# A change to a kernel

A Trainium2 kernel in raw Bass. Each change is traced through the code before it is run; then its result is given, and at the end why.

## The inputs

From the reference program:

~~~python
D_MODEL = 1024
BATCH = 1
SEQ = 1024
DEPTH = 2
N_A = DEPTH // 2
N_B = DEPTH - N_A
HEAD_DIM = 64
N_MAIN_HEADS = 12
D_MAIN = N_MAIN_HEADS * HEAD_DIM
N_MEM_HEADS = 4
D_MEMH = N_MEM_HEADS * HEAD_DIM
D_MIX = D_MAIN + D_MEMH
MEM_LEN = 256
D_DECAY_LORA = 64
D_AAA_LORA = 64
D_GATE_LORA = 160
D_SHIFT = 3 * D_MAIN + D_DECAY_LORA + D_AAA_LORA + D_GATE_LORA
D_IN_A = D_SHIFT + D_MEMH
D_IN_B = 2 * D_MAIN + D_MEMH
D_KV = 2 * D_MAIN + N_MAIN_HEADS
D_FF = 256 * (-(-8 * D_MODEL // (3 * 256)))
BLOCK_Q = 128
RMS_EPS = 1e-6
GN_EPS = 64e-5
ATTN_SCALE = HEAD_DIM ** -0.5
NEG_INF = -1e30
kernel_name = "rwkv7_fox_yoco_memory_hybrid"
_drawn_inputs = setup_inputs
def setup_inputs(seed: int = 0) -> dict:
    key = jax.random.key(seed)
    ks = iter(jax.random.split(key, 40))
    f32 = jnp.float32
    def nrm(shape, scale):
        return jax.random.normal(next(ks), shape, f32) * scale
    def gain(shape):
        return 1.0 + nrm(shape, 0.02)
    d = D_MODEL
    return {
        "x": nrm((BATCH, SEQ, d), 1.0),
        "mem": nrm((BATCH, MEM_LEN, d), 1.0),
        "mix_norm": gain((DEPTH, d)),
        "w_out": nrm((DEPTH, D_MIX, d), 0.5 * D_MIX ** -0.5),
        "mem_norm": gain((DEPTH, d)),
        "w_mem_kv": nrm((DEPTH, d, 2 * D_MEMH), d ** -0.5),
        "mem_q_gain": gain((DEPTH, HEAD_DIM)),
        "mem_k_gain": gain((DEPTH, HEAD_DIM)),
        "ffn_norm": gain((DEPTH, d)),
        "w_gate_up": nrm((DEPTH, d, 2 * D_FF), d ** -0.5),
        "w_down": nrm((DEPTH, D_FF, d), 0.5 * D_FF ** -0.5),
        "a_w_in": nrm((N_A, d, D_IN_A), d ** -0.5),
        "a_mu": jax.random.uniform(next(ks), (N_A, D_SHIFT), f32),
        "a_w0": nrm((N_A, D_MAIN), 0.5),
        "a_w_up": nrm((N_A, D_DECAY_LORA, D_MAIN), 0.1),
        "a_a0": nrm((N_A, D_MAIN), 0.5),
        "a_a_up": nrm((N_A, D_AAA_LORA, D_MAIN), 0.5 * D_AAA_LORA ** -0.5),
        "a_g_up": nrm((N_A, D_GATE_LORA, D_MAIN), D_GATE_LORA ** -0.5),
        "a_k_k": 0.85 + nrm((N_A, D_MAIN), 0.05),
        "a_k_a": 1.0 + nrm((N_A, D_MAIN), 0.05),
        "a_r_k": nrm((N_A, N_MAIN_HEADS, HEAD_DIM), 0.1),
        "a_lnx_g": gain((N_A, D_MAIN)),
        "a_lnx_b": nrm((N_A, D_MAIN), 0.02),
        "kv_norm": gain((d,)),
        "w_kv": nrm((d, D_KV), d ** -0.5),
        "b_f": 2.0 + nrm((N_MAIN_HEADS,), 0.5),
        "k_gain": gain((HEAD_DIM,)),
        "b_w_in": nrm((N_B, d, D_IN_B), d ** -0.5),
        "b_q_gain": gain((N_B, HEAD_DIM)),
    }
def setup_inputs(seed=0):
    import zlib
    import numpy as np
    out = dict(_drawn_inputs(seed))
    spreads = {}
    factors = {'mix_norm': 5.516,
     'mem_norm': 27.988,
     'mem_q_gain': 27.265,
     'mem_k_gain': 28.731,
     'ffn_norm': 20.93,
     'a_k_k': 64.0,
     'a_k_a': 3.89,
     'a_lnx_g': 64.0,
     'a_lnx_b': 64.0,
     'kv_norm': 50.464,
     'k_gain': 155.452,
     'b_q_gain': 51.049,
     'a_w0': 2.811,
     'a_w_up': 3.545,
     'b_f': 9.479}
    for name, (base, spread) in spreads.items():
        noise = np.random.default_rng([zlib.crc32(name.encode()), seed]).standard_normal(out[name].shape)
        drawn = base * np.exp(spread * noise) if base else spread * noise
        out[name] = __import__('jax').numpy.asarray(drawn.astype(out[name].dtype))
    for name, factor in factors.items():
        out[name] = (out[name] * factor).astype(out[name].dtype)
    return out
~~~

## The kernel

This version passes the check below. Parts that the changes do not touch are left out, as marked.

~~~python
from contextlib import ExitStack
from collections import namedtuple
import math
import numpy as np
import concourse.bass as bass
from concourse import mybir
ALU = mybir.AluOpType
ACT = mybir.ActivationFunctionType
F32 = mybir.dt.float32
F32R = mybir.dt.float32r
AX_X = mybir.AxisListType.X
P = 128
D = 1024
KT = D // P
T = 1024
TT = T // P
HALF = 512
M = 256
HD = 64
D_MAIN = 768
PAIRS = D_MAIN // P
MEM_PAIRS = 2
D_FF = 2816
# ... lines 24 to 26 left out
C = 64
# ... lines 28 to 30 left out
SCALE = HD ** -0.5
# ... lines 32 to 34 left out
PROJ_PAIRS = ([(("keys", c), ("vt", PAIRS + c)) for c in range(PAIRS)] + [(("head", 0), ("head", 1))]
              + [(("head", 2 + i), ("gate", PAIRS + i)) for i in range(2)] + [(("head", 12), ("head", 13))]
              + [(("head", 4 + i), ("gate", PAIRS + 2 + i)) for i in range(2)] + [(("gate", 10), ("gate", 11))])
# ... lines 38 to 40 left out
def shape_constants():
    i = np.arange(P)
    r, c = i[:, None], i[None, :]
    same = (r // C) == (c // C)
    same64 = np.arange(P)[:, None] % C
    col64 = np.arange(C)[None, :]
# ... lines 47 to 52 stand in the diff
        "upto": same64 <= col64,
        "pair0": (same64 == col64 + 1) & (same64 % 2 == 1),
    }
    for l in range(LEVELS + 1):
        b = 1 << l
        cols[f"join{l}"] = ((col64 // b) % 2 == 1) & ((same64 // b) == (col64 // b) - 1)
    out = {k: v.astype(np.float32) for k, v in cols.items()}
    out["future"] = np.where(c > r, np.float32(1e30), np.float32(0))
    out["heads"] = np.stack([(i < HD), (i >= HD)], 1).astype(np.float32)
    out["rms_eps"] = np.full((P, 1), RMS_EPS, np.float32)
    out["ones"] = np.ones((P, 1), np.float32)
    out["minus_half"] = np.full((P, 16), -0.5, np.float32)
    place, at = {}, 0
# ... lines 66 to 68 left out
    return np.concatenate(list(out.values()), 1), place
class Program:
# ... lines 71 to 74 left out
        self.ctx = ExitStack()
# ... lines 76 to 79 left out
    def phase_begins(self, name):
# ... lines 81 to 84 left out
        self.sums = self.sem("sums")
        self.root = self.sem("root")
# ... lines 87 to 108 left out
    def sb(self, ctx, name, shape, dt=F32, side="left"):
        return ctx.enter_context(self.nc.sbuf_tensor(name, shape, dt, side=side))
    def strip(self, w, row0, tiles, col0, cols=P):
        return (w[row0:row0 + tiles * P, col0:col0 + cols].rearrange("(k p) c -> p k c", p=P), tiles, cols)
    def list_units(self):
# ... lines 114 to 117 left out
        self.pairs = 0
# ... lines 119 to 146 left out
        for l in range(2):
# ... lines 148 to 158 left out
            for f in range(FT):
                gate, up = (self.strip(i["w_gate_up"][l], 0, KT, o + f * P) for o in (0, D_FF))
# ... lines 161 to 184 left out
    def load_strip(self, sp, s):
        src, tiles, cols, _ = self.strips[s]
        if s >= RAW:
            sp.wait_ge(self.w_lo, self.strips[s - RAW][3])
        sp.dma_start(self.raw[:, s % RAW, 0:tiles, 0:cols], src).then_inc(self.w_raw[s % RAW], 16)
# ... lines 190 to 199 left out
    def gain_half(self, act, s, half):
        _, tiles, cols, _ = self.strips[s]
# ... lines 202 to 209 left out
        for half in range(2):
# ... lines 211 to 266 left out
        bank = self.ps
        mm = None
        tiles = sum(unit.sizes)
# ... lines 270 to 297 left out
    def halves(self, hi, lo, width=T):
        n = min(width, HALF)
        return lambda which, k, part: (hi, lo)[which][:, k, part * n:(part + 1) * n]
    def product(self, pe, j, bank, block, start, stop):
        pe.wait_ge(self.w_lo, j + 1)
        r = j % RING
        for k in range(HK):
            for a, w in enumerate((self.whi, self.wlo)):
                for h in (self.bh, self.bl)[:2 - a]:
                    mm = self.nc.tensor.matmul(self.ps[:, bank, :], w[:, r, k, :], h[:, block, k, :],
                                               start=(start and k == 0 and a == 0 and h is self.bh),
                                               stop=(stop and k == HK - 1 and a == 1), skip_group_check=True)
        mm.then_inc(self.block_done, 1)
    def build(self):
        nc, ctx = self.nc, self.ctx
        with ctx:
            ins = self.ins
# ... lines 315 to 321 stand in the diff
            self.u_dram = dram("u_dram", (23, P, T))
            self.kv_dram = dram("kv_dram", (13, P, T))
            self.memk_dram = dram("memk_dram", (4, P, M))
            self.memv_dram = dram("memv_dram", (4, P, M))
            self.c_dram = dram("c_dram", (12, T))
            self.act_dram = dram("act_dram", (FT, P, T))
# ... lines 328 to 369 left out
    def const(self, name):
        a, b = self.place[name]
        return self.k[:, a:b]
    def mask_ht(self, name):
        return self.const(name).rearrange("p (a b c) -> p a b c", a=1, b=1).broadcast_to([P, 2, 2, C])
    def phase_load(self):
        nc, ins, ps = self.nc, self.ins, self.ps
        with ExitStack() as scope:
# ... lines 378 to 404 left out
            loads.append((at, 1, slice(0, 32), ins["a_mu"][0][20 * P:D_SHIFT].rearrange("(n p) -> n p", p=32)))
            mu_last = at
            at += 1
            for name, ap in (("mem_q_gain0", ins["mem_q_gain"][0]), ("mem_q_gain1", ins["mem_q_gain"][1]),
# ... lines 409 to 411 left out
                for h in range(2):
                    loads.append((at, 1, slice(h * HD, (h + 1) * HD), ap.rearrange("(n p) -> n p", p=HD)))
                at += 1
            self.place_params["b_f"] = at
            loads.append((at, 1, slice(0, 12), ins["b_f"].rearrange("(n p) -> n p", p=12)))
            at += 1
            rows = at
            assert rows <= P
            self.place_params["one_minus_mu"] = at
# ... lines 421 to 427 stand in the diff
            def _(sp):
                for t in range(TT):
# ... lines 430 to 435 left out
            def _(act):
                act.dma_start(self.k[:], ins["consts"]).then_inc(consts_in, 16)
                act.wait_ge(stage_zero, 1)
                for row, n, cols, src in loads[1::2]:
                    act.dma_start(stage[row:row + n, cols], src).then_inc(rows_in, 16)
# ... lines 441 to 463 left out
            def _(pe):
# ... lines 465 to 476 left out
                nc.tensor.transpose(ps[:, 4, 0:rows], stage[0:rows, :], self.const("ident")[0:rows, 0:rows]).then_inc(params_turned, 1)
            @block.gpsimd
            def _(pool):
                pool.wait_ge(stage_zero, 1)
                for row, n, cols, src in loads[0::2]:
                    pool.dma_start(stage[row:row + n, cols], src).then_inc(self.params_in, 16)
# ... lines 483 to 489 left out
    def norm_act(self, act, gain, sq):
        for k in range(KT):
            self.nc.scalar.activation(self.hh[:, k, :], self.X[:, k, :], ACT.Copy, scale=self.param(gain, k)).then_inc(self.h_hi, 1)
        for k in range(KT):
            if k >= 2:
                act.wait_ge(self.added, max(k - 2, 1))
            self.nc.scalar.activation(sq[:, k % 2, :], self.X[:, k, :], ACT.Square).then_inc(self.squared, 1)
        act.wait_ge(self.sums, 1)
        self.nc.scalar.activation(sq[:, 0, :], self.bank2(3), ACT.Sqrt, scale=1.0 / D, bias=self.const("rms_eps")).then_inc(self.root, 1)
    def norm_dve(self, dve, gain, sq, rms):
        nc, ps = self.nc, self.ps
# ... lines 501 to 504 left out
        for k in range(1, KT):
# ... lines 506 to 508 left out
            nc.vector.tensor_tensor(rms[:], sq[:, 0, :] if k == 1 else rms[:], sq[:, k % 2, :], ALU.add).then_inc(self.added, 1)
        dve.wait_ge(self.root, 1)
        nc.vector.reciprocal(rms[:], sq[:, 0, :]).then_inc(self.rms_out, 1)
        dve.wait_ge(self.rms_out, 1)
    def norm_before(self, pe, i, rms):
        def before(k):
            if i == 0:
                pe.wait_ge(self.h_lo, k + 1)
            elif k == 0:
# ... lines 518 to 521 left out
                mm.then_inc(self.sums, 1)
        return before if i in (0, 2) else None
# ... lines 524 to 541 left out
    def norm_work(self, ctx, name, rms=None):
        return dict(sq=self.sb(ctx, f"sq_{name}", [P, 2, T]),
                    rms=rms or self.sb(ctx, f"rms_{name}", [P, T]), scaled=self.sb(ctx, f"scaled_{name}", [P, 2, T]),
                    evac=self.sb(ctx, f"evac_{name}", [P, 3, T]))
    def norm_and_gemm(self, block, name, plan, work, gain):
        nc, ps = self.nc, self.ps
        sq, rms, scaled, evac = (work[n] for n in ("sq", "rms", "scaled", "evac"))
# ... lines 549 to 559 left out
        ahead, sums_least, runs_set = sem("ahead"), sem("sums_least"), sem("runs_set")
# ... lines 561 to 566 left out
        head_sq, head_sums, head_root, head_rn, head_out = (sem("head_" + m) for m in ("sq", "sums", "root", "rn", "out"))
        gate_in, soft = sem("gate_in"), sem("soft")
        mem_sq, mem_sums, mem_ms, mem_rn, mem_bc, mem_hi, mem_lo, mem_out = (
            sem("mem_" + m) for m in ("sq", "sums", "ms", "rn", "bc", "hi", "lo", "out"))
        kinds = [kind for kind, _ in plan]
        before = lambda i, kind: kinds[:i].count(kind)
# ... lines 573 to 576 left out
        def head_gain(i):
            kind, c = plan[i]
            if kind == "keys":
                return self.param("k_gain")
            if kind == "memk":
                return self.param(f"mem_k_gain{c[0]}")
            if has_mem:
                return self.param("mem_q_gain0")
            return self.param("b_q_gain" if c < PAIRS else "mem_q_gain1")
# ... lines 586 to 613 left out
        def first_products(pe, i, k):
            mmul = nc.tensor.matmul
            if (i, k) == (n - 3, 0):
                pe.wait_ge(head_root, len(heads))
# ... lines 618 to 622 left out
            elif (i, k) == (n - 3, 3):
                pe.wait_ge(sums_least, 1)
                pe.wait_ge(f["lora_ready"], 1)
                pe.wait_ge(ahead, 3 * 16)
                for j in range(2):
                    mmul(ps[:, 6 + j, :], self.X[0:HD, 6, 0:P], lora[0:HD, at_half(j)], start=True, stop=True).then_inc(f["z_mm"], 1)
            elif (i, k) in ((n - 3, 6), (n - 2, 4)):
# ... lines 630 to 632 left out
                for j in range(2):
                    if not p:
                        pe.wait_ge(f["z_act"], j + 1)
                    mmul(ps[:, 6 + j, :], self.X[HD:P, 6, p * P:(p + 1) * P], lora[HD:P, at_half(j)], start=True, stop=True).then_inc(f["a_mm"], 1)
# ... lines 637 to 646 left out
            elif (i, k) == (n - 1, 0):
                pe.wait_ge(f["rk_done"], 1)
                for j in range(2):
                    pe.wait_ge(f["a_act"], j + 3)
                    mmul(ps[:, 6 + j, :], self.const("pairsum"), tmp[:, at_half(j)], start=True, stop=True).then_inc(f["rk_sum"], 1)
        def first_activations(act, i):
            activate = nc.scalar.activation
            if i == n - 5:
                landed(act, 18)
                activate(lora[0:HD, :], lora[0:HD, :], ACT.Tanh).then_inc(f["lora_ready"], 1)
# ... lines 657 to 659 left out
                act.wait_ge(ahead, 3 * 16)
                activate(tmp, rates[:, 1, :], ACT.Square, scale=self.param("a_k_k", 1)).then_inc(f["kk_sq"], 1)
            elif i == n - 4:
                for j in range(2):
                    act.wait_ge(f["z_mm"], j + 1)
                    activate(cum[:, at_half(j)], ps[:, 6 + j, :], ACT.Sigmoid, bias=self.param("a_w0", 0)).then_inc(f["z_act"], 1)
                act.wait_ge(mem_lo, 2)
                for j in range(2):
                    act.wait_ge(f["a_mm"], j + 1)
                    activate(a0[:, at_half(j)], ps[:, 6 + j, :], ACT.Sigmoid, bias=self.param("a_a0", 0)).then_inc(f["a_act"], 1)
            elif i == n - 3:
# ... lines 671 to 677 left out
                activate(tmp, a0, ACT.Identity, scale=self.param("a_k_a", 0), bias=self.param("one_minus_k_a", 0)).then_inc(f["rate_done"], 1)
                activate(self.X[:, 6, D_MAIN:D_MAIN + 16], chunks(dec)[:, :, C - 1], ACT.Copy).then_inc(f["decay_kept"], 1)
                for j in range(2):
                    act.wait_ge(f["a_mm"], j + 3)
                    activate(rates[:, 1, at_half(j)], ps[:, 6 + j, :], ACT.Sigmoid, bias=self.param("a_a0", 1)).then_inc(f["a_act"], 1)
# ... lines 683 to 719 left out
        def _(sp):
# ... lines 721 to 723 left out
            for i in range(n + 2):
# ... lines 725 to 731 left out
                if kinds[i] in ("vt", "gate"):
                    sp.wait_ge(act_formed, before(i, kinds[i]) + 1)
                elif kinds[i] == "shift":
                    sp.wait_ge(formed, before(i, "shift") + 1)
                elif i in heads:
                    sp.wait_ge(head_out, heads.index(i) + 1)
# ... lines 738 to 741 left out
                if has_mem and i == n - 6:
                    for row, weights in ((0, "a_w_up"), (HD, "a_a_up")):
                        sp.dma_start(self.X[row:row + HD, 6, 0:D_MAIN], self.ins[weights][0]).then_inc(ahead, 16)
                    landed(sp, 7)
                    sp.wait_ge(mem_lo, 2)
                    sp.dma_start(self.rates[:, 1, :], self.u_dram[7]).then_inc(ahead, 16)
                dst, src = target(i)
                sp.dma_start(dst, src).then_inc(stored[i % 3], 16)
            if has_mem:
                sp.wait_ge(ahead, 3 * 16)
# ... lines 752 to 756 left out
        def _(pool):
            for j in range(split_from, split_to):
                if has_mem and j == self.first_block(s0 + MEM_SUM + 5):
                    pool.wait_ge(mem_ms, 1)
                    nc.gpsimd.tensor_tensor(self.mem_small[:, 2, :], self.mem_small[:, 1, :], self.const("minus_half")[:, 0:2], ALU.pow).then_inc(mem_rn, 1)
                self.split_block(pool, j)
            if has_mem:
                pool.wait_ge(sums_least, 1)
                for p in range(2):
                    nc.gpsimd.tensor_tensor(small[:, 32 + 16 * p:48 + 16 * p], small[:, 16 * p:16 * p + 16], self.const("minus_half"), ALU.pow).then_inc(f["kk_rn"], 1)
        @block.scalar
        def _(act):
            link = self.linker(act, soft)
            self.norm_act(act, gain, sq)
            for i, (kind, c) in enumerate(plan[:taken]):
                if i in mem_prep:
                    l = mem_prep[i]
                    if l == 0:
                        act.wait_ge(self.rms_out, 1)
                        for b in range(2):
                            nc.scalar.activation(sq[:, b, :], self.mem_t[:, 4 * b:4 * b + 4, :].rearrange("p k m -> p (k m)"), ACT.Square).then_inc(mem_sq, 1)
# ... lines 778 to 791 left out
                if i in heads:
# ... lines 793 to 798 left out
                    if j >= 2:
                        act.wait_ge(head_out, j - 1)
                    nc.scalar.activation(sq[:, j % 2, 0:w], evac[:, i % 3, 0:w], ACT.Square).then_inc(head_sq, 1)
                for v in turned_after(i):
                    act.wait_ge(v_turned, before(v, "vt") + 1)
# ... lines 804 to 806 left out
                if i in heads:
                    act.wait_ge(head_sums, j + 1)
                    nc.scalar.activation(sq[:, j % 2, 0:w], self.bank2(3)[:, 0:w], ACT.Sqrt, scale=1.0 / HD,
                                         bias=self.const("rms_eps")).then_inc(head_root, 1)
                if kind == "f":
# ... lines 812 to 814 left out
                    nc.scalar.activation(sq[0:12, 0, :], sq[0:12, 0, :], ACT.Ln, bias=1.0).then_inc(soft, 1)
# ... lines 816 to 818 left out
        def _(dve):
# ... lines 820 to 823 left out
            for i, (kind, c) in enumerate(plan[:taken]):
# ... lines 825 to 843 left out
                if kind == "shift":
# ... lines 845 to 849 left out
                    nc.vector.scalar_tensor_tensor(
                        out=out[:, 1:T], in0=scaled[:, j % 2, 0:T - 1], scalar=mu, in1=out[:, 1:T], op0=ALU.mult, op1=ALU.add).then_inc(formed, 1)
# ... lines 852 to 863 left out
                elif kind == "f":
                    nc.vector.tensor_tensor(sq[0:12, 1, :], u[0:12, :], rms[0:12, :], ALU.mult).then_inc(gate_in, 1)
                    dve.wait_ge(gate_in, 1)
                    nc.vector.tensor_scalar(sq[0:12, 1, :], sq[0:12, 1, :], self.param("b_f")[0:12, :], None, ALU.add).then_inc(gate_in, 1)
# ... lines 868 to 875 left out
                if i in heads:
                    j, w = heads.index(i), M if kind == "memk" else T
                    dve.wait_ge(head_root, j + 1)
                    nc.vector.reciprocal(sq[:, j % 2, 0:w], sq[:, j % 2, 0:w]).then_inc(head_rn, 1)
                    dve.wait_ge(head_rn, j + 1)
                    nc.vector.scalar_tensor_tensor(out=out[:, 0:w], in0=out[:, 0:w], scalar=head_gain(i), in1=sq[:, j % 2, 0:w],
                                                   op0=ALU.mult, op1=ALU.mult).then_inc(head_out, 1)
# ... lines 883 to 885 left out
        def _(pe):
            def head_sum(i):
                j, w = heads.index(i), M if kinds[i] == "memk" else T
                pe.wait_ge(head_sq, j + 1)
                pe.wait_ge(head_root, j)
                if turned_before(i + 1):
                    pe.wait_ge(act_formed, turned_before(i + 1))
                for at in range(0, w, HALF):
                    mm = nc.tensor.matmul(ps[:, 6 + at // HALF, 0:min(HALF, w)], self.const("pairsum"), sq[:, j % 2, at:min(at + HALF, w)], start=True, stop=True)
                mm.then_inc(head_sums, 1)
            def before_k(i):
                norm = self.norm_before(pe, i, rms)
                def before(k):
# ... lines 899 to 905 left out
            for i, (kind, c) in enumerate(plan):
# ... lines 907 to 915 left out
                for v in turned_after(i):
# ... lines 917 to 919 left out
                    pe.wait_ge(head_root, sum(1 for h in heads if h + 1 <= i))
# ... lines 921 to 931 left out
                if i == MEM_SPREAD:
                    pe.wait_ge(mem_rn, 1)
                    for t in range(2):
                        mm = nc.tensor.matmul(ps[:, 6, t * P:(t + 1) * P], self.mem_small[:, 2, t:t + 1].broadcast_to([P, P]),
                                              self.const("ident"), start=True, stop=True)
# ... lines 937 to 940 left out
    def phase_project(self):
        nc, ps, X, st, bh, bl, tokens = self.nc, self.ps, self.X, self.st, self.bh, self.bl, self.tokens
        u0, end = self.first["proj"], self.first["out1"]
        N = len(PROJ_PAIRS)
# ... lines 945 to 947 left out
        H1, H2 = slice(0, HALF), slice(HALF, T)
        T2, T1, T3, T4 = X[:, HK:KT, H2], X[:, 0:HK, H2], X[:, 0:HK, H1], X[:, HK:KT, H1]
# ... lines 950 to 955 stand in the diff
        two = lambda x: x.rearrange("p (a c) -> p a c", a=2)
        first = lambda p: self.first_block(u0 + p)
        pairs = [None] + PROJ_PAIRS
        pair_holds = lambda p, kind, c: (kind, c) in pairs[p]
        heads = [(p, i) for p in range(1, N + 1) for i in range(2) if pairs[p][i][0] in ("keys", "head")]
        heads_of = lambda p: [j for j, (q, _) in enumerate(heads) if q == p]
        values = [p for p in range(1, N + 1) if pairs[p][1][0] == "vt"]
        gates = [(p, i) for p in range(1, N + 1) for i in range(2) if pairs[p][i][0] == "gate"]
        scalings = [(p, i) for p in range(1, N + 1) for i in range(2)]
        scale_no = lambda p, i: scalings.index((p, i)) + 1
        head_gain = lambda kind, c: self.param("k_gain" if kind == "keys" else "b_q_gain" if c < PAIRS else "mem_q_gain1")
        with ExitStack() as ctx:
            self.phase_begins("proj")
            sg = self.sem
            t_formed, t_hi, t_lo = sg("t_formed"), sg("t_hi"), sg("t_lo")
# ... lines 971 to 977 stand in the diff
            block = ctx.enter_context(nc.Block())
            @block.sync
            def _(sp):
                def store(p, i):
                    kind, c = pairs[p][i]
                    if kind in ("keys", "head"):
                        sp.wait_ge(head_out, heads.index((p, i)) + 1)
                    elif kind == "vt":
                        sp.wait_ge(v_out, values.index(p) + 1)
# ... lines 987 to 990 left out
                def first_operands():
                    sp.wait_ge(f_stored, 16)
                    wanted = [max(p for p in range(1, N + 1) if pair_holds(p, kind, c)) for kind, c in
                              (("keys", 0), ("vt", PAIRS), ("head", 0), ("gate", PAIRS))]
# ... lines 995 to 1029 left out
            def _(act):
# ... lines 1031 to 1037 left out
                def square_head(j):
                    p, i = heads[j]
                    act.wait_ge(scaled, scale_no(p, i))
                    if j >= 2:
                        act.wait_ge(head_out, j - 1)
# ... lines 1043 to 1049 stand in the diff
                def snap(p, i, part, bank):
                    copy(out(p, i)[:, part, :], ps[:, bank, :]).then_inc(snapped, 1)
                copy(bh[:, 1:6:4, HK - 1, :], two(X[:, KT - 1, :])).then_inc(self.h_hi, 1)
# ... lines 1053 to 1056 left out
                act.wait_ge(self.sums, 1)
                nc.scalar.activation(tokens[:, 0, :], ps[:, 6, 0:TT], ACT.Sqrt, scale=1.0 / D, bias=self.const("rms_eps")).then_inc(self.root, 1)
# ... lines 1059 to 1063 left out
                self.cast_block(act, first(1) + 6)
                act.wait_ge(rms_spread, 1)
                act.wait_ge(t_lo, 4)
                copy(rms, ps[:, 6:8, :]).then_inc(rms_kept, 1)
                for p in range(1, N + 1):
                    j, b = first(p), base(p)
                    before, own = heads_of(p - 1), heads_of(p)
                    kinds = [kind for kind, _ in pairs[p - 1]] if p > 1 else []
                    def ahead(i):
                        if p < N:
                            self.cast_block(act, j + 7 + i)
                    def gain_part(i):
                        if p + 2 <= N:
                            self.gain_half(act, self.units[u0 + p + 2].strips[i // 2], i % 2)
                    act.wait_ge(self.block_done, j + 1)
                    if p <= 2:
                        act.wait_ge(t_lo, 2)
                    else:
                        act.wait_ge(stored[p % 2][0], 16 * ((p - 1) // 2))
                    snap(p, 0, 0, b)
                    ahead(0)
                    if before:
                        root_head(before[0])
                    if len(before) == 2:
                        square_head(before[1])
                    ahead(1)
                    gain_part(0)
                    act.wait_ge(self.block_done, j + 3)
                    snap(p, 0, 1, b)
                    ahead(2)
                    gain_part(1)
                    act.wait_ge(self.block_done, j + 4)
                    if p <= 2:
                        act.wait_ge(t_lo, 1)
                    else:
                        act.wait_ge(stored[p % 2][1], 16 * ((p - 1) // 2))
# ... lines 1100 to 1113 stand in the diff
                        act.wait_ge(f_in, 2)
                        nc.scalar.activation(f_soft, two(f_log), ACT.Abs).then_inc(f_part, 1)
                        act.wait_ge(f_part, 1)
                        nc.scalar.activation(f_soft, f_soft, ACT.Exp, scale=-1.0).then_inc(f_part, 1)
                    if p == 2:
                        act.wait_ge(f_part, 2)
                        nc.scalar.activation(f_soft, f_soft, ACT.Ln, bias=1.0).then_inc(f_part, 1)
                    if own:
                        square_head(own[0])
                    if p == N:
                        open_gate(N, 0)
                    act.wait_ge(self.block_done, j + 7)
                    snap(p, 1, 0, b)
                    ahead(6)
                open_gate(N, 1)
            @block.vector
            def _(dve):
                tt = nc.vector.tensor_tensor
                def sum_rest(n):
                    dve.wait_ge(t_hi, (2, 1, 3, 4)[n])
                    b, x = sums_of[n]
                    tt(bl[:, b, :, :], x, bh[:, b, :, :].bitcast(F32), ALU.subtract).then_inc(t_lo, 1)
# ... lines 1136 to 1141 left out
                def scale(p, i):
                    if i == 0:
                        dve.wait_ge(summed, 3 * p)
                    else:
                        dve.wait_ge(snapped, 4 * p)
# ... lines 1147 to 1158 stand in the diff
                dve.wait_ge(self.squared, 1)
                tt(acc, acc, square, ALU.add).then_inc(self.added, 1)
                self.early_sums(dve, u0 + 1)
# ... lines 1162 to 1167 left out
                dve.wait_ge(self.root, 1)
                nc.vector.reciprocal(tokens[:, 1, :], tokens[:, 0, :]).then_inc(self.rms_out, 1)
# ... lines 1170 to 1175 left out
                tt(two(f_log), ps[0:12, 0:2, :], rms[0:12], ALU.mult).then_inc(f_in, 1)
                dve.wait_ge(f_in, 1)
                nc.vector.tensor_scalar(f_log, f_log, self.param("b_f")[0:12, :], None, ALU.add).then_inc(f_in, 1)
# ... lines 1179 to 1201 stand in the diff
                        nc.vector.scalar_tensor_tensor(out=two(f_log), in0=two(f_log), scalar=0.0, in1=f_soft,
                                                       op0=ALU.min, op1=ALU.subtract).then_inc(f_in, 1)
                        dve.wait_ge(f_in, 4)
# ... lines 1205 to 1210 left out
            def _(pe):
# ... lines 1212 to 1215 left out
                def before_k(k):
                    if k == 5:
                        pe.wait_ge(self.added, 1)
                        for t in range(TT):
                            mm = mmul(ps[:, 6, t:t + 1], acc[:, t * P:(t + 1) * P], self.const("ones"), start=True, stop=True)
# ... lines 1221 to 1240 stand in the diff
                        mm = nc.tensor.transpose(ps[:, 6 + t // 4, (t % 4) * P:(t % 4 + 1) * P],
                                                 out(p, 1)[:, t // 4, (t % 4) * P:(t % 4 + 1) * P], self.const("ident"))
                    mm.then_inc(v_turned, 1)
                self.plain_gemm(pe, u0, base(0), operand, before_k=before_k)
                pe.wait_ge(self.rms_out, 1)
                for t in range(TT):
                    mm = mmul(ps[:, 6 + t // 4, (t % 4) * P:(t % 4 + 1) * P], tokens[:, 1, t:t + 1].broadcast_to([P, P]),
                              self.const("ident"), start=True, stop=True)
                mm.then_inc(rms_spread, 1)
                for p in range(1, N + 1):
                    j, b = first(p), base(p)
                    before = heads_of(p - 1)
                    if p == 2:
                        pe.wait_ge(f_in, 1)
                    if p > 2:
                        pe.wait_ge(snapped, 4 * (p - 2))
                        pe.wait_ge(summed, 3 * (p - 2))
                    self.product(pe, j, b, 0, True, False)
                    if before:
                        head_sum(before[0])
                    self.product(pe, j + 1, b + 2, 1, True, True)
# ... lines 1262 to 1280 stand in the diff
        nc, ins, ps = self.nc, self.ins, self.ps
        STEPS = T // 256
        S = PAIRS * STEPS
        NC = T // C
        with ExitStack() as ctx:
# ... lines 1286 to 1298 left out
            runs = sb("runs", [P, T])
# ... lines 1300 to 1307 left out
            tmp, sq = sb("tmp", [P, T]), sb("sq_r", [P, T])
# ... lines 1309 to 1343 left out
            half = (slice(0, C), slice(C, P))
# ... lines 1345 to 1349 left out
            sums = ps[:, 6, 4 * C:4 * C + 16]
# ... lines 1351 to 1394 left out
            def _(pe):
# ... lines 1396 to 1400 left out
                def head_sums(j, to):
# ... lines 1402 to 1440 left out
                def gate_product(p, j):
                    cols = slice(p * P, (p + 1) * P)
# ... lines 1443 to 1640 left out
            def _(act):
                copy = lambda out, x: nc.scalar.activation(out, x, ACT.Copy)
                def decay_sigmoid(p, j):
                    act.wait_ge(z_mm, 2 * p + j + 1)
                    act.wait_ge(cum_free, p)
                    nc.scalar.activation(cum[:, at_half(j)], side(j, True), ACT.Sigmoid, bias=self.param("a_w0", p)).then_inc(z_act, 1)
                def rate_sigmoid(p, j):
                    act.wait_ge(piece_mm, 5 * STEPS * (p - 1))
                    act.wait_ge(a_mm, 2 * p + j + 1)
                    nc.scalar.activation(a[:, p % 2, at_half(j)], side(j, True), ACT.Sigmoid, bias=self.param("a_a0", p)).then_inc(a_act, 1)
                def kk_square(p):
# ... lines 1652 to 1655 left out
                    nc.scalar.activation(sq[:], key(p), ACT.Square, scale=self.param("a_k_k", p)).then_inc(kk_sq, 1)
# ... lines 1657 to 1663 left out
                def key_rate(p):
# ... lines 1665 to 1667 left out
                    nc.scalar.activation(tmp[:], a[:, p % 2, :], ACT.Identity, scale=self.param("a_k_a", p),
                                         bias=self.param("one_minus_k_a", p)).then_inc(rate_done, 1)
# ... lines 1670 to 1674 left out
                def group_square(p, j):
# ... lines 1676 to 1678 left out
                    nc.scalar.activation(sq[:, at], y[:, p % 2, at], ACT.Square).then_inc(gn_sq, 1)
                def group_form(p, j):
                    act.wait_ge(gn_scaled, 2 * p + j + 1)
                    now = y[:, p % 2, at_half(j)]
                    nc.scalar.activation(now, now, ACT.Identity, scale=self.param("a_lnx_g", p), bias=self.param("a_lnx_b", p)).then_inc(gn_formed, 1)
# ... lines 1684 to 2018 left out
    def spread(self, cols, slot, tiles=TT):
        nc, ps = self.nc, self.ps
# ... lines 2021 to 2030 left out
    def phase_fox(self):
        nc, ps = self.nc, self.ps
        with ExitStack() as ctx:
            sb = lambda n, shape: self.sb(ctx, f"fox_{n}", shape)
            self.phase_begins("fox")
            sg = self.sem
            q, k, v, gate, decay = zip(*(self.fox_operands(b) for b in range(2)))
# ... lines 2038 to 2042 left out
            scale = sb("scale", [P, 2, HALF])
# ... lines 2044 to 2046 left out
            shared, spread, scaled, summed, stored = sg("shared"), sg("spread"), sg("scaled"), sg("summed"), sg("stored")
            block = ctx.enter_context(nc.Block())
            units = [(p, t) for p in range(PAIRS) for t in (7, 3, 6, 2, 5, 1, 4, 0)]
            N = len(units)
# ... lines 2051 to 2087 left out
            def _(pe):
# ... lines 2089 to 2101 left out
                def values(n):
# ... lines 2103 to 2233 left out
    def phase_mem_attention(self, layer):
        nc, ps = self.nc, self.ps
        name = f"mem{layer}"
        with ExitStack() as ctx:
            sb = lambda n, shape: self.sb(ctx, f"{name}_{n}", shape)
            self.phase_begins(name)
            sg = self.sem
# ... lines 2241 to 2245 left out
            scale = sb("scale", [P, 2, HALF])
            scored, lowest, exped = sg("scored"), sg("lowest"), sg("exped")
            turned, copied = sg("turned"), sg("copied")
            shared, spread, scaled, summed, stored = sg("shared"), sg("spread"), sg("scaled"), sg("summed"), sg("stored")
# ... lines 2250 to 2253 left out
            N = len(units)
# ... lines 2255 to 2267 left out
            def _(pe):
# ... lines 2269 to 2285 left out
                def values(n):
# ... lines 2287 to 2370 left out
    def phase_out_and_ffn(self, l, scope, kept_scope):
        nc, ps = self.nc, self.ps
# ... lines 2373 to 2375 left out
        with ExitStack() as ctx:
            self.alloc_h(ctx, f"o{l}")
            sq = self.sb(ctx, f"sq_o{l}", [P, 2, T])
# ... lines 2379 to 2435 left out
    def phase_ffn(self, l, acc, scope, kept_scope):
        nc, ps, X, st = self.nc, self.ps, self.X, self.st
# ... lines 2438 to 2449 left out
        with ExitStack() as ctx:
# ... lines 2451 to 2455 left out
            sg = self.sem
            rms_spread, t_formed, t_hi, t_lo = sg("rms_spread"), sg("t_formed"), sg("t_hi"), sg("t_lo")
            snapped, summed, scaled, silu_done = sg("snapped"), sg("summed"), sg("scaled"), sg("silu")
# ... lines 2459 to 2465 left out
            gate = lambda f: X[:, 4 + 2 * (f % 2):6 + 2 * (f % 2), H2]
# ... lines 2467 to 2520 left out
            def _(act):
# ... lines 2522 to 2564 left out
                for f in range(1, FT):
                    j, b = first(f), base(f + 1)
                    def ahead(*blocks):
                        for i in blocks:
                            if f + 1 < FT:
                                self.cast_block(act, j + 7 + i)
                            elif i < groups[0][1]:
                                cast_tile(i)
# ... lines 2573 to 2781 left out
        nc, ps = self.nc, self.ps
# ... lines 2783 to 2833 left out
~~~

## The check

Each version is built for the chip and then run in the instruction-level simulator with its race detector on. The run must end, and the outputs must be finite and agree with the reference within bounds. A version can fail by a data race, a semaphore race, a deadlock, NaN or inf, wrong values, a read of memory that it has not written, or a refusal by the build. The simulator fills memory that was never written with NaN and refuses most reads of bytes that still belong to an earlier tile.

## Change 1, to the kernel above

~~~diff
--- before.py
+++ after.py
@@ -47,6 +47,7 @@
     cols = {
         "ident": (r == c),
         "pairsum": (r // HD) == (c // HD),
+        "spread16": np.float32(1 / 16) * ((r % 32) // 16 == c // HD),
         "centre": (r == c) - np.float32(1 / HD) * ((r // HD) == (c // HD)),
         "ident64": same64 == col64,
         "before": same64 < col64,
@@ -315,7 +316,7 @@
             self.X = self.sb(ctx, "x_res", [P, KT, T])
             n = ins["consts"].shape[1]
             self.k = self.sb(ctx, "consts_sb", [P, n])
-            self.params = self.sb(ctx, "params_sb", [P, 192])
+            self.params = self.sb(ctx, "params_sb", [P, 160])
             self.ps = ctx.enter_context(nc.psum_tensor("ps", [P, 8, HALF], F32))
             dram = lambda name, shape: nc.dram_tensor(name, shape, F32, kind="Internal").ap()
             self.x_dram = dram("x_dram", (P, KT, T))
@@ -421,7 +422,7 @@
             at += 21
             self.place_params["one_minus_k_a"] = at
             at += PAIRS
-            assert at <= 192
+            assert at <= 160
             def turned_to(t):
                 return self.X[:, :, t * P:(t + 1) * P] if t < TT else self.mem_t[:, :, (t - TT) * P:(t - TT + 1) * P]
             @block.sync
@@ -950,6 +951,8 @@
         sums_of = ((2, T2), (3, T1), (4, T3), (6, T4))
         out = lambda p, i: X[:, (4, 0)[i] + 2 * (p % 2):(6, 2)[i] + 2 * (p % 2), H2]
         head_work = lambda j: X[:, 2 * (j % 2):2 * (j % 2) + 2, H1]
+        QUARTER = T // 4
+        head_roots = lambda j: head_work(j)[:, 0, 0:QUARTER]
         rms, f_soft = X[:, 4:6, H1], X[0:12, 6:8, H1]
         f_log, f_ones = acc[0:12, :], square[0:12, :]
         base = lambda e: 3 * (e % 2)
@@ -971,7 +974,7 @@
             rms_spread, rms_kept = sg("rms_spread"), sg("rms_kept")
             f_in, f_part, f_out = sg("f_in"), sg("f_part"), sg("f_out")
             snapped, summed, scaled = sg("snapped"), sg("summed"), sg("scaled")
-            head_sq, head_sums, head_root, head_rn, head_out = (sg("head_" + n) for n in ("sq", "sums", "root", "rn", "out"))
+            head_sq, head_sums, head_root, head_rn, head_spread, head_out = (sg("head_" + n) for n in ("sq", "sums", "root", "rn", "spread", "out"))
             v_turned, v_out, gate_out = sg("v_turned"), sg("v_out"), sg("gate_out")
             stored = [[sg(f"stored{r}_{i}") for i in range(2)] for r in range(2)]
             f_stored = sg("f_stored")
@@ -1043,7 +1046,7 @@
                     nc.scalar.activation(head_work(j), out(p, i), ACT.Square).then_inc(head_sq, 1)
                 def root_head(j):
                     act.wait_ge(head_sums, j + 1)
-                    nc.scalar.activation(head_work(j), ps[:, 6:8, :], ACT.Sqrt, scale=1.0 / HD, bias=self.const("rms_eps")).then_inc(head_root, 1)
+                    nc.scalar.activation(head_roots(j), ps[:, 6, 0:QUARTER], ACT.Sqrt, scale=1.0 / HD, bias=self.const("rms_eps")).then_inc(head_root, 1)
                 def open_gate(p, i):
                     act.wait_ge(scaled, scale_no(p, i))
                     nc.scalar.activation(out(p, i), out(p, i), ACT.Sigmoid).then_inc(gate_out, 1)
@@ -1100,14 +1103,14 @@
                     snap(p, 1, 1, b + 1)
                     ahead(3)
                     gain_part(2)
+                    if "gate" in kinds:
+                        open_gate(p - 1, 1)
+                    ahead(4)
                     if len(before) == 2:
                         root_head(before[1])
-                    if "gate" in kinds:
-                        open_gate(p - 1, 1)
                     if "vt" in kinds:
                         act.wait_ge(v_turned, values.index(p - 1) + 1)
                         copy(out(p - 1, 1), ps[:, 6:8, :]).then_inc(v_out, 1)
-                    ahead(4)
                     gain_part(3)
                     ahead(5)
                     if p == 1:
@@ -1147,12 +1150,13 @@
                         dve.wait_ge(summed, 3 * p - 1)
                     dve.wait_ge(rms_kept, 1)
                     tt(out(p, i), out(p, i), rms, ALU.mult).then_inc(scaled, 1)
+                def invert_head(j):
+                    dve.wait_ge(head_root, j + 1)
+                    nc.vector.reciprocal(head_roots(j), head_roots(j)).then_inc(head_rn, 1)
                 def finish_head(j):
                     p, i = heads[j]
-                    dve.wait_ge(head_root, j + 1)
-                    nc.vector.reciprocal(head_work(j), head_work(j)).then_inc(head_rn, 1)
-                    dve.wait_ge(head_rn, j + 1)
-                    nc.vector.scalar_tensor_tensor(out=out(p, i), in0=out(p, i), scalar=head_gain(*pairs[p][i]), in1=head_work(j),
+                    dve.wait_ge(head_spread, j + 1)
+                    nc.vector.scalar_tensor_tensor(out=out(p, i), in0=out(p, i), scalar=head_gain(*pairs[p][i]), in1=ps[:, 6:8, :],
                                                    op0=ALU.mult, op1=ALU.mult).then_inc(head_out, 1)
                 dve.wait_ge(self.h_hi, 1)
                 tt(bl[:, 1:6:4, HK - 1, :], two(X[:, KT - 1, :]), bh[:, 1:6:4, HK - 1, :].bitcast(F32), ALU.subtract).then_inc(self.h_lo, 1)
@@ -1179,23 +1183,27 @@
                 nc.vector.memset(f_ones, 1.0).then_inc(f_in, 1)
                 for p in range(1, N + 1):
                     j, b = first(p), base(p)
-                    before = heads_of(p - 1)
+                    before, late = heads_of(p - 1), heads_of(p - 2)
+                    if len(late) == 2:
+                        finish_head(late[1])
                     if p > 1:
                         scale(p - 1, 1)
                     if p < N:
                         self.early_sums(dve, u0 + p + 1)
                     if before:
-                        finish_head(before[0])
+                        invert_head(before[0])
                     dve.wait_ge(self.block_done, j + 2)
                     dve.wait_ge(snapped, 4 * p - 3)
                     tt(out(p, 0)[:, 0, :], out(p, 0)[:, 0, :], ps[:, b + 2, :], ALU.add).then_inc(summed, 1)
                     if p < N:
                         self.late_sums(dve, u0 + p + 1)
+                    if before:
+                        finish_head(before[0])
                     dve.wait_ge(self.block_done, j + 5)
                     dve.wait_ge(snapped, 4 * p - 1)
                     tt(out(p, 1)[:, 1, :], out(p, 1)[:, 1, :], ps[:, b, :], ALU.add).then_inc(summed, 1)
                     if len(before) == 2:
-                        finish_head(before[1])
+                        invert_head(before[1])
                     if p == 3:
                         dve.wait_ge(f_part, 3)
                         dve.wait_ge(f_in, 3)
@@ -1221,20 +1229,27 @@
                         mm.then_inc(self.sums, 1)
                     if k == KT - 1:
                         pe.wait_ge(self.h_lo, 1)
+                quarters = [(i, head_work_at) for i, head_work_at in enumerate([(h, c) for h in range(2) for c in (slice(0, QUARTER), slice(QUARTER, HALF))])]
+                rows = lambda i: slice(32 * i, 32 * (i + 1))
                 def head_sum(j):
                     pe.wait_ge(head_sq, j + 1)
                     pe.wait_ge(rms_kept, 1)
                     if j:
-                        pe.wait_ge(head_root, j)
+                        pe.wait_ge(head_out, j)
                     turned = sum(p < heads[j][0] for p in values)
                     if turned:
                         pe.wait_ge(v_out, turned)
-                    for half in range(2):
-                        mm = mmul(ps[:, 6 + half, :], self.const("pairsum"), head_work(j)[:, half, :], start=True, stop=True)
+                    for i, (h, cols) in quarters:
+                        mm = mmul(ps[rows(i), 6, 0:QUARTER], self.const("pairsum")[:, HD - 16:HD + 16], head_work(j)[:, h, cols], start=True, stop=True)
                     mm.then_inc(head_sums, 1)
+                def spread_head(j):
+                    pe.wait_ge(head_rn, j + 1)
+                    for i, (h, cols) in quarters[::2] + quarters[1::2]:
+                        mm = mmul(ps[:, 6 + h, cols], self.const("spread16")[rows(i), :], head_roots(j)[rows(i), :], start=True, stop=True)
+                    mm.then_inc(head_spread, 1)
                 def turn_values(p):
                     pe.wait_ge(scaled, scale_no(p, 1))
-                    pe.wait_ge(head_root, heads_of(p)[-1] + 1)
+                    pe.wait_ge(head_out, heads_of(p)[-1] + 1)
                     if values.index(p):
                         pe.wait_ge(v_out, values.index(p))
                     for t in range(TT):
@@ -1262,19 +1277,23 @@
                     pe.wait_ge(t_lo, 2)
                     pe.wait_ge(snapped, 4 * p - 3)
                     self.product(pe, j + 2, b, 2, False, False)
+                    if before:
+                        spread_head(before[0])
                     self.product(pe, j + 3, b + 1, 3, True, False)
+                    pe.wait_ge(t_lo, 3)
+                    pe.wait_ge(snapped, 4 * p - 2)
+                    self.product(pe, j + 4, b, 4, False, False)
                     if len(before) == 2:
                         head_sum(before[1])
                     if p - 1 in values:
                         turn_values(p - 1)
-                    pe.wait_ge(t_lo, 3)
-                    pe.wait_ge(snapped, 4 * p - 2)
-                    self.product(pe, j + 4, b, 4, False, False)
                     pe.wait_ge(snapped, 4 * p - 1)
                     self.product(pe, j + 5, b + 1, 5, False, True)
                     pe.wait_ge(t_lo, 4)
                     pe.wait_ge(summed, 3 * p - 1)
                     self.product(pe, j + 6, b, 6, False, True)
+                    if len(before) == 2:
+                        spread_head(before[1])
         self.block_upto, self.raw_upto = split_to, self.raw_upto + len(loads)
         self.phase_over()
     def phase_rwkv(self):
~~~

### Trace

1. The hunks in order.
- `shape_constants` gains `"spread16"`, a [128,128] constant.
- `params_sb` shrinks from 192 to 160 columns, and its assert follows.
- `QUARTER = 256` and `head_roots(j) = X[:, 2*(j%2), 0:256]` are new names.
- Semaphore `head_spread` is new.
- ACT: `root_head` reads only `ps[:, 6, 0:256]`. `open_gate(p-1,1)` and `ahead(4)` move before `root_head(before[1])`.
- DVE: `finish_head` is split into `invert_head` and a multiply that reads `ps[:, 6:8, :]`. The second head of a pair finishes one trip later through `late`.
- PE: `head_sum` writes four 32-row strips of bank 6, `spread_head` writes banks 6 and 7, product j+4 moves ahead of `head_sum(before[1])` and `turn_values`, and two waits change from `head_root` to `head_out`.

2. Constants. `(r % 32) // 16 == c // HD` broadcasts (128,1) against (1,128). Row r holds 1/16 in columns 0..63 if r%32 < 16, otherwise in 64..127. `v.astype(np.float32)` makes it fp32, and the concatenation places it by name. It sits in SBUF with the other constants, loaded by `act.dma_start(self.k[:], ins["consts"])` in `phase_load`.

3. Does 160 hold the parameters? `assert rows <= P` gives rows at most 128. Then come 21 columns and PAIRS = 6, so `at` is at most 155 and the assert holds.
SBUF grows by 512 B and shrinks by 128 B, a net 384 B per partition. The full allocation is in left-out lines, so no total can be formed.

4. Arithmetic of `head_sum`. The stationary operand is `pairsum[:, 48:80]`: its first 16 columns select partitions 0..63 and the next 16 select 64..127. For i=0..3 the moving operand is (half 0, 0:256), (0, 256:512), (1, 0:256), (1, 256:512), and the output goes to partitions 32i..32i+31 of bank 6, columns 0:256.
All 128 rows of `ps[:, 6, 0:256]` are therefore written before Sqrt reads them. The starts 0, 32, 64, 96 are legal column tiles by the Trainium skill's TensorE page.
The strips share a bank but not a quadrant, so one `start=True` does not disturb another strip.

5. Arithmetic of `spread_head`. K is 32 at partition 32i for both operands, M is 128, N is 256. Sixteen equal rows times 1/16 return the reciprocal root for each head, and strip i goes back to (h, cols) of banks 6+h. The four outputs tile both banks fully. Every matmul starts and stops its own group, so the second `start=True` in bank 6 clears only bits and keeps data.

6. Are the four spread matmuls a bank conflict? `quarters[::2] + quarters[1::2]` issues i = 0, 2, 1, 3: row tiles 0, 64, 32, 96 into banks 6, 7, 6, 7. Row tiles 0 and 32 both write bank 6 at disjoint columns, with only one matmul to bank 7 between and no wait.
The Trainium skill's PSUM page says different row tiles may not access one bank at the same time, and software must see to it. The TensorE page says matmuls start and end in program order, but row tiles can overlap by all but about 4 ns.
On silicon this is a real exposure that no printed line closes. Whether the check's simulator overlaps two matmuls of one in-order queue is not shown. It stays open as the chief risk.

7. Other banks 6/7 orders.
- `head_sum(j)` waits `head_out >= j`, so the previous DVE read is complete, and `v_out` for earlier values.
- `spread_head(j)` waits `head_rn`, which follows `head_root`, so Sqrt's read of bank 6 is over.
- `turn_values` waits `head_out` of its pair's head and the previous `v_out`.
- A fresh head sum waits `v_out` of the turned pair.

No reader of banks 6/7 is left unordered.

8. `head_roots` reuse. Sqrt overwrites part of `head_work(j)` after `head_sums`, which sits on the last in-order matmul. `square_head(j)` for the same slot waits `head_out >= j-1`, so head j-2 is finished, which itself followed `head_spread`. Both the PE read and the DVE write are covered. The removed `dve.wait_ge(head_rn, j + 1)` is replaced by PE's wait on `head_rn` and DVE's wait on `head_spread`.

9. DVE operands. The multiply has in0 in SBUF and in1 in PSUM, one PSUM tensor, which is legal. Its in0 was written by `scale` on DVE; the chain `scaled`, `head_sq`, `head_sums`, `head_root`, `head_rn`, `head_spread` orders that.

10. First and middle trips. At p=1 `before` and `late` are empty.
At p=2, PE runs product j, `head_sum(0)`, j+1, j+2, then waits `head_rn`. ACT reaches `root_head(0)` after `snap(2,0,0)` and `ahead(0)`; DVE inverts after `scale(1,1)` and `early_sums`. None needs product j+3.
If `ahead(0)` needed j+3 finished, this would lock. Old `ahead(1)` already preceded the snapshot that frees j+4, so the ring requires at most j+3 there and at most j+2 for `ahead(0)`. The cast's exact waits are left out.

11. Two-head trips. Pair 7 holds heads 6 and 7. At p=8: j+4, `head_sum(7)` after `head_out >= 7`, which DVE supplied with `finish_head(6)` after `late_sums`. ACT then does `ahead(4)` and `root_head(7)`; DVE inverts after the second sum; PE spreads after j+6.
At p=9 DVE begins with `finish_head(7)`, making `head_out` 8, and `head_sum(8)` waits for 8. Product j+6 needs `summed` 3p-1, which precedes the invert. No cycle closes.

12. Late finish against slot reuse. `out(9,1)` is `out(7,1)`. `snap(9,1,1)` waits `stored[1][1]` for 64, and the store waits `head_out` 8, so the order holds. Its supply does not rest on later ACT work of p=8. SP's store and load sequence is partly left out. Pair 10 repeats this at p=12. Pair 12 has one head, finished at p=13, and pair 13 has none, so nothing is left unfinished.

13. Values. At p=7, `turn_values(6)` waits `head_out` 6, supplied by DVE before it waits for block j+5. ACT copies after `ahead(4)`. The moved `open_gate` concerns pairs with at most one head, so it meets no second root.

14. Weighing. Values, counts and buffer reuse close. Residual risks are the row-tile overlap in bank 6, then the untotalled 384 B. The riskiest new access is DVE's read of `ps[:, 6:8, :]`, closed by `dve.wait_ge(head_spread, j + 1)` on one side and `pe.wait_ge(head_out, j)` on the other. The forecast is a pass, with a bank conflict as the nearest alternative.

Verdict before the run: it passes the check (chance of passing: 68 in 100).

### Result

The version failed with a data race.

~~~text
PsumBankConflict: PSUM bank conflict (core 0): PE WRITE(ps) and the earlier PE WRITE(ps) both use PSUM bank 6, partitions 0-31, and nothing orders them: the earlier instruction is PE instruction #10922 and engine PE is only synchronized with PE instructions through #10897. PSUM collision: two Tensor Engine matmuls from different row tiles (stationary operands at SBUF partitions 0 and 32, tiling mode 32x128) write the same PSUM bank quadrant (partitions 0-127 and 0-127) without ordering. The PE array runs different row tiles of one tiling mode concurrently; on trn2 this is NRT error 1004 (PSUM_COLLISION) at 4 or more fp32 columns per matmul and silently wrong sums at 1-2 columns.
Prior Instruction I-21546 :  PE Matmult wait:S[proj_head_rn]>=1 out=[dt.float32@ps_set+3072:[[4096, 128], [1, 256]]] in=[dt.float32@x_res_set:[[8192, 32], [1, 256]], dt.float32@consts_sb_set+256:[[1300, 32], [1, 128]]] start_tensor_calc=True stop_tensor_calc=True tile_size=(32, 128) tile_position=(0, 0) 
Current Instruction I-21548 :  PE Matmult out=[dt.float32@ps_set+3328:[[4096, 128], [1, 256]]] in=[dt.float32@x_res_set+262144:[[8192, 32], [1, 256]], dt.float32@consts_sb_set+41856:[[1300, 32], [1, 128]]] start_tensor_calc=True stop_tensor_calc=True tile_size=(32, 128) tile_position=(32, 0) 
~~~

## Trying a fix

Step 6 found this: I-21546 and I-21548 are the `spread_head` matmuls for i = 0 and i = 1, row tiles 0 and 32, both in bank 6. Tiles 64 and 96 repeat the slip in bank 7. A completion wait must part the two passes.

~~~diff
--- before.py
+++ after.py
@@ -1156,5 +1156,5 @@
                 def finish_head(j):
                     p, i = heads[j]
-                    dve.wait_ge(head_spread, j + 1)
+                    dve.wait_ge(head_spread, 2 * j + 2)
                     nc.vector.scalar_tensor_tensor(out=out(p, i), in0=out(p, i), scalar=head_gain(*pairs[p][i]), in1=ps[:, 6:8, :],
                                                    op0=ALU.mult, op1=ALU.mult).then_inc(head_out, 1)
@@ -1245,7 +1245,10 @@
                 def spread_head(j):
                     pe.wait_ge(head_rn, j + 1)
-                    for i, (h, cols) in quarters[::2] + quarters[1::2]:
-                        mm = mmul(ps[:, 6 + h, cols], self.const("spread16")[rows(i), :], head_roots(j)[rows(i), :], start=True, stop=True)
-                    mm.then_inc(head_spread, 1)
+                    for turn in range(2):
+                        if turn:
+                            pe.wait_ge(head_spread, 2 * j + 1)
+                        for i, (h, cols) in quarters[turn::2]:
+                            mm = mmul(ps[:, 6 + h, cols], self.const("spread16")[rows(i), :], head_roots(j)[rows(i), :], start=True, stop=True)
+                        mm.then_inc(head_spread, 1)
                 def turn_values(p):
                     pe.wait_ge(scaled, scale_no(p, 1))
~~~

Tiles 0 and 64 write banks 6 and 7, and their completion precedes tiles 32 and 96. `head_spread` now gains two per head, so PE waits for 2j+1 and DVE for 2j+2. The PE wait rests only on matmuls already issued, so it closes no cycle, and no space is added. Remaining risks are a fault this one hid, such as the left-out store order around the late second head, or the 384 B growth. A pass is likely. Chance of passing: 83 in 100.

The patched version passed the check.

The passing run confirms the wait between the two passes; the patched version was not run on a chip. The patch cures the fault in both banks. It gives up overlap between the passes, including pairs such as tiles 0 and 96 that write different banks, and holds PE until the first pass completes. "must part the two passes" is too strong: a K = 128 stationary operand for each strip, with zeros outside that strip and all 128 rows of the roots as the moving operand, would also avoid different row tiles.

## Why change 1 failed

The rule comes from the Trainium skill's PSUM page: matmuls from different row tiles of one tiling mode may not write one bank quadrant without ordering. Before the change, `pairsum` matmuls with all 128 rows filled banks 6 and 7, one per bank, so no two row tiles met.

A chip would be harmed: the page measures error 1004 at four or more fp32 columns, and these matmuls write 256 (not run on a chip).

The trace in hindsight. Step 6 found the place, gave the order 0, 2, 1, 3 and said "no printed line closes" the exposure, then left it open because "Whether the check's simulator overlaps two matmuls of one in-order queue is not shown". The assumption was that issue in one queue might count as order. The PSUM page that it cites leaves the synchronization of row tiles to software. The check runs a race detector and lists a data race as a failure, so an unclosed pair with no wait was a finding.

Step 6 also followed only bank 6 and did not say that tiles 64 and 96 meet in bank 7.

Step 14 then ranked an unclosed hazard below a pass and named the DVE read as riskiest. Step 7 asked about readers and the hand-over between helpers, and did not weigh the writes inside one `spread_head` call.

To carry over. When a change makes matmuls contract over fewer than 128 rows at different start partitions, list the row tile and the PSUM bank quadrants of each matmul; two different row tiles of one tiling mode that write one bank quadrant need the first one's completion ordered before the second, by a wait or an explicit drain on PE or by a chain of waits through another engine, since another matmul in between or queue order does not suffice.
